# A change to a kernel

A Trainium2 kernel in raw Bass. Each change is traced through the code before it is run; then its result is given, and at the end why.

## The inputs

From the reference program:

~~~python
D_MODEL = 1024
BATCH = 1
SEQ = 256
DEPTH = 2
HEAD_DIM_ATTN = 64
N_HEADS_SB = 8
N_HEADS_DIL = 8
WIDTH_SB = N_HEADS_SB * HEAD_DIM_ATTN
WIDTH_DIL = N_HEADS_DIL * HEAD_DIM_ATTN
ATTN_WIDTH = WIDTH_SB + WIDTH_DIL
DIL_CONFIGS = ((128, 1), (512, 4), (2048, 16))
Q_BLOCK = 128
NUM_BUCKETS = 32
MAX_DISTANCE = 2048
N_HEADS_MLSTM = 8
HEAD_DIM_MLSTM = D_MODEL // N_HEADS_MLSTM
MLSTM_WIDTH = N_HEADS_MLSTM * HEAD_DIM_MLSTM
MLSTM_CHUNK = 128
CONV_WIDTH = 4
FORGET_BIAS_LO = 3.0
FORGET_BIAS_HI = 6.0
D_FF = 2816
N_EVEN = (DEPTH + 1) // 2
N_ODD = DEPTH // 2
EPS = 1e-6
N_EVEN_2 = (DEPTH + 1) // 2
N_ODD_2 = DEPTH // 2
HEAD_DIM = 64
NEG = -1e30
BIG = 1e30
NORM_EPS = 1e-6
N_BUCKETS = 32
MAX_DISTANCE_2 = 1024
N_BIAS_HEADS = 8
NSA_HEADS = 8
NSA_KV_HEADS = 2
NSA_GROUP = NSA_HEADS // NSA_KV_HEADS
CMP_LEN = 32
CMP_STRIDE = 16
CMP_HIDDEN = 256
SLC_BLOCK = 64
SLC_TOPN = 16
NSA_WINDOW = 512
NSA_QBLOCK = 128
MOBA_HEADS = 8
MOBA_BLOCK = 256
MOBA_TOPK = 3
MLA_HEADS = 4
def setup_inputs(seed=0):
    out = dict(first_inputs(seed))
    for name, value in second_inputs(seed + 1).items():
        if name != "x":
            out[name + "_2"] = value
    return out
def setup_inputs(seed=0):
    import zlib
    import numpy as np
    out = dict(_drawn_inputs(seed))
    spreads = {}
    factors = {'mlstm_head_g': 3.473,
     'rel_table_2': 3.129,
     'final_norm_2': 8.362,
     'norm_mix_2': 8.0,
     'norm_ffn_2': 3.498,
     'nsa_pos_k_2': 8.0,
     'nsa_pos_v_2': 8.0,
     'nsa_ck_w1_2': 4.53,
     'nsa_ck_w2_2': 5.074,
     'mla_q_norm_2': 8.0,
     'mla_kv_norm_2': 8.0,
     'mla_w_q_up_2': 3.111,
     'swa_sinks_2': 46.57}
    for name, (base, spread) in spreads.items():
        noise = np.random.default_rng([zlib.crc32(name.encode()), seed]).standard_normal(out[name].shape)
        drawn = base * np.exp(spread * noise) if base else spread * noise
        out[name] = jnp.asarray(drawn.astype(out[name].dtype))
    for name, factor in factors.items():
        out[name] = (out[name] * factor).astype(out[name].dtype)
    return out
~~~

## The kernel

This version passes the check below. Parts that the changes do not touch are left out, as marked.

~~~python
import math
from contextlib import ExitStack
import numpy as np
import concourse.bass as bass
from concourse import mybir
F32 = mybir.dt.float32
F32R = mybir.dt.float32r
ALU = mybir.AluOpType
ACT = mybir.ActivationFunctionType
AX = mybir.AxisListType
P = 128
T = 256
TT = T // P
D = 1024
KT = D // P
DH = 64
H = 8
FF = 2816
FC = FF // 256
E = 16
FE = 512
# ... lines 22 to 30 left out
MH = 4
VW = P + 1
# ... lines 33 to 38 stand in the diff
    log_part = 16 + (scaled * np.float32(16)).astype(np.int32)
    return np.where(d < 16, d, np.minimum(log_part, 31))
# ... lines 41 to 52 left out
C_IOTA = C_FLIP + P
# ... lines 54 to 56 left out
def shape_constants():
# ... lines 58 to 61 left out
    for at, mask in ((C_STICK, np.where(j > p, 0, NEG)), (C_MINCL, j >= p)):
# ... lines 63 to 85 left out
    rows = np.zeros((32, 5, W3), np.float32)
# ... lines 87 to 94 left out
def spread(ap, axis, n):
    dims = [list(x) for x in ap.ap]
    return bass.AP(ap.tensor, ap.offset, dims[:axis] + [[0, n]] + dims[axis:])
def build(nc, I, out):
    ctx = ExitStack()
    with ctx:
# ... lines 101 to 116 left out
        ccol = sb("ccol", [P, KT])
        bias_addr = -(-nc.sbuf_base // 32) * 32
        biasT = sb("biasT", [P, H, W3])
        big_addr = -(-nc.sbuf_base // 32) * 32
        big = sb("big", [P, 8192])
        wide_addr = -(-nc.sbuf_base // 32) * 32
# ... lines 123 to 128 stand in the diff
        small = sb("small", [P, 512])
        aux = sb("aux", [P, 1664])
# ... lines 131 to 134 left out
        psum = ctx.enter_context(nc.psum_tensor("psum", [P, 8, 512], F32))
        wh = [sb(f"wh{i}", [P, SLOT], F32R) for i in range(2)]
        wh += [nc.alloc_sbuf_tensor_at(f"wh{2 + i}", [P, SLOT], F32R, offset=wide_addr + 4 * SLOT * i) for i in range(2)]
# ... lines 138 to 143 stand in the diff
        rowbuf = nc.dram_tensor("bias_rows", (3, H, P, W3), F32, kind="Internal").ap()
        onerow = nc.dram_tensor("bias_row", (3, H, W3), F32, kind="Internal").ap()
        loaded = [sem(f"slot{i}_loaded") for i in range(RING)]
        piece_used = sem("piece_used")
        split = sem("piece_split")
        high = sem("high")
# ... lines 150 to 200 left out
        slots_set = sem("slots_set")
        slot_weights = sem("slot_weights")
        slot_weights_out = sem("slot_weights_out")
        gathered, gather_high, gather_low = sem("gathered"), sem("gather_high"), sem("gather_low")
        moe_gated, moe_hidden, moe_turned = sem("moe_gated"), sem("moe_hidden"), sem("moe_turned")
        moe_high, moe_low, moe_added = sem("moe_hidden_high"), sem("moe_hidden_low"), sem("moe_added")
        slots_turned, slots_kept = sem("slots_turned"), sem("slots_kept")
        y_high, y_low, returned = sem("y_high"), sem("y_low"), sem("y_returned")
        half_down, half_added = sem("last_half_down"), sem("last_half_added")
        half_high, half_low = sem("last_half_high"), sem("last_half_low")
# ... lines 211 to 213 left out
        def slot(n, shape):
            k, w = shape
            return ring[n % RING][:, 0:k * w].rearrange("p (k w) -> p k w", k=k)
# ... lines 217 to 235 left out
        GU, DN, GUM = (KT, 256), (2, D), (KT // 2, FE)
# ... lines 237 to 242 left out
        def parts(n, shape):
            k, w = shape
            return [b[:, 0:k * w].rearrange("p (k w) -> p k w", k=k) for b in (wh[n % PARTS], low[n % RING])]
# ... lines 246 to 251 left out
        def moe_index(which, q, half):
            if which == "d":
                return 4 + 6 * q + 4 + half if q < E - 1 else 6 * E - 2 + half
            return (0 if q == 0 else 4 + 6 * (q - 1)) + (2 if which == "u" else 0) + half
# ... lines 256 to 260 left out
        def block_of(q, w):
            return 5 * (q // 4) + w
# ... lines 263 to 289 left out
        M_PRE, M_V = 0, 4096
# ... lines 291 to 293 left out
        N_POS, N_U, N_GT, N_KCMP, N_CS, N_CPT, N_GV = 6656, 6720, 7232, 7360, 7392, 7648, 7904
# ... lines 295 to 300 left out
        def t2(at, scale=1.0):
# ... lines 302 to 337 left out
        PROJ_AT, at = {}, 0
# ... lines 339 to 385 left out
        at, steps = 0, 0
# ... lines 387 to 395 left out
        STAGES = []
# ... lines 397 to 449 left out
        for name, _, _ in STAGES:
# ... lines 451 to 481 left out
        def _(sp):
            def load(n, src, shape):
                if n >= RING:
                    sp.wait_ge(piece_used, n - RING + 1)
                sp.dma_start(slot(n, shape), src).then_inc(loaded[n % RING], 16)
            def chunked(n, source, chunks):
                def piece(which, c):
# ... lines 489 to 516 left out
        def _(pool):
# ... lines 518 to 537 left out
            def adaln(layer, first):
# ... lines 539 to 542 left out
                def load(j):
                    pool.dma_start(ada_w[j % 2], w[first + j // 4][j % 4]).then_inc(ada_in[j % 2], 16)
                def load_ada_bias(turn):
                    pool.dma_start(ada_bias, bias[first + turn]).then_inc(ada_bias_in, 16)
# ... lines 547 to 552 left out
                for j in range(rounds):
                    turn, r = j // 4, j % 4
                    q, total = q0 + turn, ada_sum[turn % 2]
# ... lines 556 to 558 left out
                    piece, n = ada_w[j % 2], 17 * q + 4 * r
# ... lines 560 to 565 left out
                    if r == 3:
                        pool.wait_ge(ada_bias_in, 16 * (q + 1))
                        step(17 * q + 17, total[0:1, :], total[0:1, :], ada_bias, ALU.add)
                        pool.dma_start(modpart[layer][first + turn], total).then_inc(ada_out, 16)
# ... lines 570 to 584 left out
            for s, (name, args, used) in enumerate(STAGES):
                if name == "setup":
# ... lines 587 to 590 left out
                    for i in range(3):
                        pool.dma_start(rowbuf[i], spread(onerow[i], 1, P)).then_inc(rows_out, 16)
# ... lines 593 to 633 left out
        PIECE0, n_piece, extra = [], 0, iter(())
# ... lines 635 to 637 left out
        for name, args, _ in STAGES:
            PIECE0.append(n_piece)
            SQ0.append(n_sq)
            n_piece += (3 * args[0] if name == "ffn" else 6 * E if name == "moe" else len(PROJ[args[0]]) if name == "project"
                        else 4 if name == "outproj" else raw_pieces(name, args))
            n_sq += 2 if name in ("norm", "final") or (name == "residual" and args[0] == "norm") else 0
        SPLIT0 = [PIECE0[s] - sum(raw_pieces(n, a) for n, a, _ in STAGES[:s])
# ... lines 645 to 650 stand in the diff
            if s >= len(STAGES) or STAGES[s][0] not in ("ffn", "project"):
                return []
            if STAGES[s][0] == "ffn":
                return [GU] * 2
            return [(KT, n) for n in WIDTHS[STAGES[s][1][0]][0:2]]
# ... lines 656 to 659 left out
        def wait_tile(eng, s, t):
            if t == 0:
                eng.wait_ge(tile_done, ran(s, "residual") + 1)
            elif STAGES[s - 1][0] == "moe":
                eng.wait_ge(returned, WINDOWS * ran(s, "moe"))
            else:
                eng.wait_ge(piece_used, PIECE0[s])
# ... lines 667 to 674 left out
            eng.wait_ge(gain_in[g % GAINBUFS], 16 * (g // GAINBUFS + 1))
        GB, UB = 4, 6
# ... lines 677 to 683 stand in the diff
        y_sum = [bias_cols[:, D * w:D * (w + 1)] if w < 3 else wide[:, :, :, :].rearrange("p a h w -> p (a h w)")
                 [:, 4096 + D * (w - 3):4096 + D * (w - 2)] for w in range(WINDOWS)]
        y_h, y_l = ([t[:, :, :].rearrange("p k t -> p (k t)")[:, D * i:D * (i + 1)] for i in range(2)] for t in (xh, xl))
        back = [nrmr[:, T * w:T * (w + 1)] for w in range(WINDOWS)]
        R_LOC, R_SLOTW, R_AFF = 800, 808, 900
        def gather_parts(part):
            if part == 0:
# ... lines 691 to 699 stand in the diff
        cv = big[:, M_PRE:M_PRE + 4096].rearrange("p (m t) -> p m t", t=T)
        conv_sum = [wide_flat[:, 4864 + T * i:4864 + T * (i + 1)] for i in range(2)]
# ... lines 702 to 712 left out
        def _(pe):
            def mm(out_, lhsT, rhs, start, stop, **kw):
                return pe.matmul(out_, lhsT, rhs, start=start, stop=stop, **kw)
            def piece_in(n):
                pe.wait_ge(loaded[n % RING], slot_count(n))
            def used(last, n):
                last.then_inc(piece_used, 1)
# ... lines 720 to 726 stand in the diff
                mm(out_, sh, ml, False, False)
                return mm(out_, sl, mh, False, last)
            def both(ap, *index):
                return [a[index] for a in ap]
# ... lines 731 to 739 left out
            def turn_pads():
                pe.wait_ge(setup_dve, 3)
                for i in range(2):
                    for t in range(TT):
                        lo, at = 383 - P * t, 32 * i + 8 * t
# ... lines 745 to 760 left out
            def ffn(s, k, chunks):
                n0 = PIECE0[s]
                c0, h0 = ffn_bases(k)
                steps = 3
                def gate_up_products(c):
                    if c >= 2:
                        pe.wait_ge(hidden, h0 + steps * (c - 1))
                    for which, bank in (("g", GB + c % 2), ("u", UB + c % 2)):
# ... lines 769 to 778 left out
                        last.then_inc(piece_used, 1)
                def down_products(c):
# ... lines 781 to 789 left out
                    if c < chunks - 1:
# ... lines 791 to 794 left out
                        last.then_inc(piece_used, 1)
                    else:
                        for t in range(TT):
# ... lines 798 to 800 left out
                            last.then_inc(tile_done if t == 0 else piece_used, 1)
# ... lines 802 to 806 left out
            def project(s, k, name):
                widths = WIDTHS[name]
                for j, pieces in enumerate(PROJ[name]):
# ... lines 810 to 828 left out
                    last.then_inc(piece_used, 1)
# ... lines 830 to 833 left out
            def outproj(s, k):
                for j in range(4):
# ... lines 836 to 845 left out
                    last.then_inc(piece_used, 1)
# ... lines 847 to 879 left out
            def soft_attention(s, k, names):
# ... lines 881 to 890 left out
                def turn_probs(name, p, side):
                    a = SOFT[name]
                    j, h = a["pair0"] + p, a["pair"](p)[side]
                    pe.wait_ge(expd, 4 * j + 2 * side + 2)
# ... lines 895 to 1096 left out
                mm(psum[:, 5, 8:12], ones, chosen[:, 1], False, True).then_inc(route_pe, 1)
            def gather(k, part):
# ... lines 1099 to 1108 stand in the diff
                        kt, w = per * j + i, width * P
                        for t in range(TT):
                            for rows in (rows_h, rows_l):
                                last = mm(psum[:, bank, i * w:(i + 1) * w], rows[:, t, kt * P:(kt + 1) * P],
                                          onehot[:, t, first:first + width, :].rearrange("p w j -> p (w j)"),
# ... lines 1114 to 1121 left out
            def moe(s, k, layer):
                n0, b0, a0 = PIECE0[s], BLOCKS * k, (BLOCKS - 1) * k
                def gate_up(q):
# ... lines 1125 to 1138 stand in the diff
                                    if q == 0:
                                        pe.wait_ge(slot_weights_out, k + 1)
                                    if before(q, w) >= 0:
# ... lines 1142 to 1170 stand in the diff
                                pe.wait_ge(moe_low, b0 + block_of(q, w) + 1)
                                if before(q, w) >= 0:
                                    pe.wait_ge(moe_added, a0 + before(q, w) + 1)
# ... lines 1174 to 1179 stand in the diff
                                                 both(piece, slice(0, P), i, slice(side * 512, (side + 1) * 512)),
                                                 f == 0, f == 3)
                        last.then_inc(piece_used, 1)
                def turn_hidden(q):
# ... lines 1184 to 1190 stand in the diff
                    pe.wait_ge(moe_gated, b0 + 2)
                    pe.wait_ge(moe_low, b0 + 2)
                    pe.wait_ge(moe_added, a0 + 2)
                    for w in range(WINDOWS):
                        for t in range(TT):
                            at = T * w + P * t
                            last = pe.transpose(psum[:, at // 512, at % 512:at % 512 + P],
                                                onehot[:, t, w, :].bitcast(F32), ident)
# ... lines 1199 to 1211 stand in the diff
                    if w == 0:
                        pe.wait_ge(slots_kept, k + 1)
                        pe.wait_ge(moe_added, a0 + 17)
                    for t in range(TT):
                        for side in range(2):
# ... lines 1217 to 1250 left out
        def _(act):
# ... lines 1252 to 1256 left out
            def high_part(n, shape):
                act.wait_ge(loaded[n % RING], slot_count(n))
                if n >= PARTS:
                    act.wait_ge(piece_used, n - PARTS + 1)
                w = shape[0] * shape[1]
                act.activation(wh[n % PARTS][:, 0:w], ring[n % RING][:, 0:w], ACT.Copy).then_inc(high, 1)
# ... lines 1263 to 1265 left out
            def setup(s, k):
# ... lines 1267 to 1269 left out
                act.activation(small[:, S_R:S_R + 8], small[:, S_R:S_R + 8], ACT.Silu).then_inc(setup_act, 1)
# ... lines 1271 to 1273 left out
            def norm(s, k, m):
                if s == 0:
                    act.wait_ge(x_in, 16)
                for t in range(TT):
# ... lines 1278 to 1280 left out
                    root_mean(stat[:, t:t + 1], D).then_inc(squared, 1)
# ... lines 1282 to 1287 left out
            def ffn(s, k, chunks):
                n0 = PIECE0[s]
                c0, h0 = ffn_bases(k)
# ... lines 1291 to 1293 left out
                def silu_of_gate(c):
                    act.wait_ge(piece_used, chunk_piece(n0, "g", c, chunks) + 1)
                    if c >= 2:
                        act.wait_ge(hidden, h0 + n * (c - 1))
                    act.activation(hT[c % 2][:, :, :], psum[:, GB + c % 2, :].rearrange("p (f t) -> p f t", f=2),
                                   ACT.Silu).then_inc(gated, 1)
# ... lines 1300 to 1308 left out
            def early_highs(s):
                for j, shape in enumerate(early_after(s)):
                    high_part(PIECE0[s + 1] + j, shape)
            def moe(s, k, layer):
# ... lines 1313 to 1319 stand in the diff
                    for j, bank in enumerate(banks):
                        act.wait_ge(gathered, gather_count(k, part, j))
                        act.activation(hi[:, per * j:per * (j + 1), :],
                                       psum[:, bank, :].rearrange("p (k t) -> p k t", k=per), ACT.Copy)\
                            .then_inc(gather_high, 1)
                def silu_of(q):
                    act.wait_ge(piece_used, n0 + moe_index("g", q, 1) + 1)
# ... lines 1327 to 1334 stand in the diff
                        if q >= 1:
                            act.wait_ge(piece_used, n0 + moe_index("d", q - 1, 1) + 1)
                        act.activation(hh[w == 1][:, :, :].rearrange("p f t -> p (f t)"), psum[:, UA[w == 1], :],
                                       ACT.Copy).then_inc(moe_high, 1)
# ... lines 1339 to 1343 left out
                def outputs_high(w):
                    act.wait_ge(moe_added, a0 + 15 + w + 1)
                    if w >= 2:
                        act.wait_ge(returned, WINDOWS * k + w - 1)
                    act.activation(y_h[w % 2], y_sum[w], ACT.Copy).then_inc(y_high, 1)
# ... lines 1349 to 1351 left out
                for m, which, q, half in order_:
# ... lines 1353 to 1358 left out
                    if which == "u" and half == 1 and q == E - 1:
                        outputs_high(2)
                    if q == 0 and which == "u" and half == 1:
# ... lines 1362 to 1368 stand in the diff
                outputs_high(3)
# ... lines 1370 to 1376 stand in the diff
                widths = WIDTHS[name]
                act.wait_ge(ada_out, 16 * {"attn": 3, "mlstm": 9}.get(name, 12))
                for j, pieces in enumerate(PROJ[name]):
                    if j + 2 < len(widths):
                        high_part(PIECE0[s] + j + 2, (KT, widths[j + 2]))
                    act.wait_ge(piece_used, PIECE0[s] + j + 1)
# ... lines 1383 to 1413 left out
            def gates(j):
# ... lines 1415 to 1423 left out
                if j in (6, 8, 10, 12):
                    g = j // 2 - 3
                    act.wait_ge(gates_dve, 8 + 16 * (g + 1))
                    part = big[:, M_PRE + 1024 * g:M_PRE + 1024 * (g + 1)]
# ... lines 1428 to 1432 left out
            def residual(s, k, kind, coef):
                if kind == "norm":
                    for t in range(TT):
# ... lines 1436 to 1439 left out
                        root_mean(stat[:, t:t + 1], D, halved=coef == 0.5).then_inc(squared, 1)
# ... lines 1441 to 1459 left out
            def soft_attention(s, k, names):
                run = pairs_of(names)
                for i, (name, p) in enumerate(run):
# ... lines 1463 to 1465 left out
                    for h in a["pair"](p):
                        for t, (lo, hi) in ((1, (P, W3)), (0, (0, P))):
                            nmx, total = (small[:, a[c] + 2 * h + t:a[c] + 2 * h + t + 1] for c in ("nmx", "sum"))
                            act.activation(wide[:, 0, h, lo:hi], wide[:, 0, h, lo:hi], ACT.Exp, bias=nmx,
                                           accum_out=total).then_inc(expd, 1)
# ... lines 1471 to 1474 left out
                    if names == EVEN_RUN and i == 2:
                        act.wait_ge(piece_used, PIECE0[s] + 4)
# ... lines 1477 to 1510 left out
            def latent(s, k):
# ... lines 1512 to 1520 left out
                act.wait_ge(piece_used, n + 1)
# ... lines 1522 to 1526 left out
                act.wait_ge(piece_used, n + 2)
# ... lines 1528 to 1535 left out
            def router(s, k):
# ... lines 1537 to 1539 left out
                act.activation(route[0:E, R_AFF:R_AFF + T], psum[0:E, 0, 0:T], ACT.Sigmoid).then_inc(route_act, 1)
# ... lines 1541 to 1557 left out
        def _(dve):
# ... lines 1559 to 1566 left out
            def tt(out_, a, b, op):
                return dve.tensor_tensor(out_, a, b, op)
# ... lines 1569 to 1636 left out
            def turn(s, k):
                for q in range(4):
                    f = 4 * (q % 2)
                    place = (slice(0, P), slice(f, f + 4), slice((q // 2) * P, (q // 2 + 1) * P))
                    dve.wait_ge(turn_high, 4 * k + q + 1)
# ... lines 1642 to 1648 stand in the diff
            def outproj(s, k):
                for j in range(len(early(s)), 4):
                    low_part(s, PIECE0[s] + j, GU)
# ... lines 1652 to 1661 left out
            def ffn(s, k, chunks):
                n0 = PIECE0[s]
                c0, h0 = ffn_bases(k)
                n = 3
                def hidden_features(c):
                    h, v = hT[c % 2][:, :, :], h0 + n * c
                    up = psum[:, UB + c % 2, :].rearrange("p (f t) -> p f t", f=2)
                    dve.wait_ge(gated, c0 + c + 1)
                    dve.wait_ge(piece_used, chunk_piece(n0, "u", c, chunks) + 1)
                    tt(h, h, up, ALU.mult).then_inc(hidden, 1)
                    dve.wait_ge(hidden, v + 1)
                    if c >= 2:
                        dve.wait_ge(piece_used, chunk_piece(n0, "d", c - 2, chunks) + 1)
                    dve.tensor_copy(hh[c % 2][:, :, :], h).then_inc(hidden, 1)
                    dve.wait_ge(hidden, v + 2)
                    tt(hl[c % 2][:, :, :], h, hh[c % 2][:, :, :].bitcast(F32), ALU.subtract).then_inc(hidden, 1)
# ... lines 1678 to 1688 left out
            def moe(s, k, layer):
                n0, b0, a0 = PIECE0[s], BLOCKS * k, (BLOCKS - 1) * k
# ... lines 1691 to 1697 stand in the diff
                    for j, bank in enumerate(banks):
                        dve.wait_ge(gather_high, gather_count(k, part, j))
                        to = slice(per * j, per * (j + 1))
                        tt(lo[:, to, :], psum[:, bank, :].rearrange("p (k t) -> p k t", k=per),
                           hi[:, to, :].bitcast(F32), ALU.subtract).then_inc(gather_low, 1)
                def weighted_hidden(q):
# ... lines 1704 to 1728 stand in the diff
                gather_rests(0)
                low_of(0)
                dve.wait_ge(slot_weights, k + 1)
                mark(dve.tensor_copy(weight, psum[:, 5, 16:16 + 4 * WINDOWS]), slot_weights_out, k + 1)
                for m in range(1, PARTS):
                    low_of(m)
                for m, which, q, half in order_:
                    if which == "u" and half == 1:
                        weighted_hidden(q)
# ... lines 1738 to 1744 stand in the diff
                        outputs_low(1)
                    if q == E - 1 and which == "u" and half == 1:
                        outputs_low(2)
                    if which == "d" and half == 1:
                        if q + 1 < E:
                            hidden_low(q + 1)
                            add_outputs(q)
                    if which == "d" and half == 1 and q == E - 2:
                        outputs_low(3)
                        early_lows(s)
# ... lines 1755 to 1766 stand in the diff
            def residual(s, k, kind, coef):
                g = GAIN0[s]
# ... lines 1769 to 1795 left out
            def stick(s, k):
                for p in range(H // 2):
                    dve.wait_ge(stick_pe, p + 1)
                    for lo, hi, bank in ((0, T, p % 2), (T, W3, 6 + p % 2)):
                        tt(wide[:, 0, 2 * p:2 * p + 2, lo:hi],
                           psum[:, bank, 0:2 * (hi - lo)].rearrange("p (h w) -> p h w", h=2),
                           spread(const[:, C_STICK + lo:C_STICK + hi], 1, 2), ALU.add).then_inc(stick_dve, 1)
# ... lines 1803 to 1838 left out
            def scaled_values(name):
# ... lines 1840 to 1844 left out
                if a["pad"] is not None:
                    total = small[:, a["pad"] + 16:a["pad"] + 32].rearrange("p (t h) -> p h t", t=TT)
# ... lines 1847 to 1853 left out
                for t in range(TT):
# ... lines 1855 to 1859 left out
                    else:
                        part = wide_flat[:, 3072 + 512 * t:3584 + 512 * t].rearrange("p (h w) -> p h w", h=heads)
                        link(tt(part, y, f, ALU.mult))
                        dve.wait_ge(scaled, 2 * a["index"])
                        tt(o, o, part, ALU.add).then_inc(scaled, 1)
# ... lines 1865 to 1986 left out
            def blocks(i):
                at = (N_KC, N_VC)[i]
                for v in range(2):
                    for odd in range(2):
                        p0 = 64 * v
                        part = big[p0:p0 + 64, at + odd:at + odd + 1]
# ... lines 1993 to 1996 left out
            def compressed(i):
# ... lines 1998 to 2005 left out
                if i == 4:
                    dve.wait_ge(comp_pe, 3)
                    for v in range(2):
                        rows, at = slice(64 * v, 64 * v + 64), N_KCMP + 16 * v
                        dve.tensor_copy(big[rows, at:at + NCMP], psum[rows, 7, 0:NCMP]).then_inc(comp_dve, 1)
                    tt(vblock.rearrange("p (h w) -> p h w", h=H), spread(psum[:, 7, 64:128], 1, H),
                       spread(const[:, C_BLOCK:C_BLOCK + H], 2, 64), ALU.mult).then_inc(comp_dve, 1)
                if i == 5:
                    dve.wait_ge(cmp_pe, 1)
                    ps = psum[:, 7, 0:256].rearrange("p (g t v n) -> p g t v n", g=4, t=TT, v=2)
                    for v in range(2):
                        heads = slice(4 * v, 4 * v + 4)
                        for t, n in ((0, 7), (1, NCMP)):
                            lo = P * t + 31
# ... lines 2020 to 2024 left out
                    tt(cS, cS, spread(mx, 3, 16), ALU.subtract).then_inc(cmp_dve, 1)
# ... lines 2026 to 2033 left out
                if i in (8, 9):
                    t = i - 8
                    part = wide_flat[:, 3072 + 512 * t:3584 + 512 * t].rearrange("p (h w) -> p h w", h=H)
# ... lines 2037 to 2084 left out
            def router(s, k):
# ... lines 2086 to 2095 left out
                total = at(672, 2)
# ... lines 2097 to 2132 left out
            def place_slots(k, at, ranks, chosen):
                counted = at(688, 3, 4)
                position, pgt, peq = at(704, 1, 4), at(712, 1, 4, 4), at(728, 1, 4, 4)
                first, more, mine = at(764, 4), at(768, 4), at(772, 2, 4)
                seat, seats = at(780, 2), at(784, 2, 5)
                found, groups = at(832, 4, 4), at(848, 4)
                iota = const[:, C_IOTA:C_IOTA + P]
# ... lines 2140 to 2148 left out
                link(dve.scalar_tensor_tensor(out=first, in0=place, scalar=float(P), in1=more,
                                              op0=ALU.mult, op1=ALU.add))
                link(tt(mine, counted[:, 0:2, :], spread(first, 1, TT), ALU.add))
                link(tt(mine, mine, chosen, ALU.mult))
                link(dve.tensor_reduce(seat, mine, AX.X, ALU.add))
# ... lines 2154 to 2161 stand in the diff
                   "outproj": outproj, "residual": residual, "stick": stick, "soft": soft_attention,
                   "mlstm": mlstm, "latent": latent, "router": router, "final": final}
            dve.wait_ge(const_in, 16)
            dve.wait_ge(x_in, 16)
            for s, (name, args, _) in enumerate(STAGES):
# ... lines 2167 to 2181 left out
    I = {name: nc.dram_tensor(f"in_{name}", a.shape, F32, kind="ExternalInput").ap() for name, a in arrays.items()}
# ... lines 2183 to 2186 left out
~~~

## The check

Each version is built for the chip and then run in the instruction-level simulator with its race detector on. The run must end, and the outputs must be finite and agree with the reference within bounds. A version can fail by a data race, a semaphore race, a deadlock, NaN or inf, wrong values, a read of memory that it has not written, or a refusal by the build. The simulator fills memory that was never written with NaN and refuses most reads of bytes that still belong to an earlier tile. The race detector takes semaphore waits and drains, with what follows from them, as order. Queue order serves between TensorE's matmuls and transposes, except in the row-tile case below; on another engine it does not order a compute instruction's write after an earlier compute instruction's read, whatever the distance. It also counts as data races, when nothing orders them, two engines on one PSUM bank and 32-partition quadrant, reads included; two matmuls from different row tiles of one tiling mode into one bank and quadrant; and two Pool instructions in which different Q7 cores both read or both write the same 16 partitions, the cores being counted from each operand's start partition. A wait on an engine's compute instruction covers its earlier compute instructions. Most reads of SBUF or PSUM bytes last written under another tensor's name are refused, padding included.

## Change 1, to the kernel above

~~~diff
--- before.py
+++ after.py
@@ -33,6 +33,7 @@
 WINDOWS = 5
 SLOTS_ALL = WINDOWS * P
 BLOCKS = 20
+HALF = P // 2
 def bucket_table(max_distance, distances):
     d = np.maximum(distances, 0)
     scaled = np.log(np.maximum(d, 1).astype(np.float32) / np.float32(16)) / np.float32(math.log(max_distance / 16))
@@ -123,6 +124,7 @@
         wide = sb("wide", [P, 2, H, W3])
         sq_addr = -(-nc.sbuf_base // 32) * 32
         hT = [sb(f"hT{i}", [P, 2, T]) for i in range(2)]
+        hh_addr = -(-nc.sbuf_base // 32) * 32
         hh = [sb(f"hh{i}", [P, 2, T], F32R) for i in range(2)]
         hl = [sb(f"hl{i}", [P, 2, T], F32R) for i in range(2)]
         PT = [sb(f"PT{i}", [P, W3]) for i in range(2)]
@@ -138,6 +140,7 @@
         bigr = nc.alloc_sbuf_tensor_at("bigr", [P, 8192], F32R, offset=big_addr)
         biasr = nc.alloc_sbuf_tensor_at("biasr", [P, TT, D], F32R, offset=bias_addr)
         tailr = nc.alloc_sbuf_tensor_at("tailr", [P, TT, D], F32R, offset=wide_addr + 8 * SLOT)
+        small_hidden = nc.alloc_sbuf_tensor_at("small_hidden", [P, 2 * T], F32, offset=hh_addr)
         sq = nc.alloc_sbuf_tensor_at("squares", [P, D], F32, offset=sq_addr)
         nrmr = nc.alloc_sbuf_tensor_at("nrmr", [P, TT * D], F32R, offset=nrm_addr)
         modpart = nc.dram_tensor("adaln_parts", (2, 6, P, D), F32, kind="Internal").ap()
@@ -645,6 +648,12 @@
                   for s in range(len(STAGES))]
         SPREAD0 = [sum(a[0] in ("ada", "gate") for n, a, _ in STAGES[:s] if n in ("norm", "residual"))
                    for s in range(len(STAGES))]
+        def unsplit(q):
+            return q % 4 == 3
+        def unsplit_until(n):
+            return sum(PIECE0[s] + moe_index(which, q, half) <= n
+                       for s, (name, _, _) in enumerate(STAGES) if name == "moe"
+                       for q in range(E) if unsplit(q) for which in "gud" for half in range(2))
         def early(s):
             if s < len(STAGES) and STAGES[s][0] == "outproj":
                 return [GU] * max(0, 2 - PIECE0[s] % PARTS)
@@ -677,7 +686,7 @@
         route = aux
         GA, UA, YA = (4, 0), (5, 1), (6, 2)
         x23 = [bigr[:, 2048 * i:2048 * (i + 1)].rearrange("p (k t) -> p k t", k=KT) for i in range(2)]
-        x4 = [bigr[:, 4096 + 1024 * i:5120 + 1024 * i].rearrange("p (k t) -> p k t", k=KT) for i in range(2)]
+        x4 = big[:, 4096:5120].rearrange("p (k t) -> p k t", k=KT)
         onehot = bigr[:, 6144:6144 + 2 * SLOTS_ALL].rearrange("p (t w j) -> p t w j", t=TT, j=P)
         rows_h, rows_l = biasr, tailr
         bias_cols = biasT[:, :, :].rearrange("p h w -> p (h w)")
@@ -691,9 +700,9 @@
                 return (xh, xl), 0, 2, (2, 3, 6, 7), 2
             if part == 1:
                 return x23, 2, 2, (2, 3, 6, 7), 2
-            return x4, 4, 1, (4, 0), 4
+            return (x4, None), 4, 1, (4, 0), 4
         def window_x(w, kt):
-            (hi, lo), first, _, _, _ = gather_parts(0 if w < 2 else 1 if w < 4 else 2)
+            (hi, lo), first, _, _, _ = gather_parts(0 if w < 2 else 1)
             return [a[:, kt, (w - first) * P:(w - first + 1) * P] for a in (hi, lo)]
         def gather_count(k, part, j):
             return 10 * k + (0, 4, 8)[part] + j + 1
@@ -720,7 +729,7 @@
                 pe.wait_ge(piece_used, n + 1)
                 pe.nop().then_inc(split, 1)
             def split_in(n):
-                pe.wait_ge(split, n + 1)
+                pe.wait_ge(split, n + 1 - unsplit_until(n))
             def three(out_, stationary, moving, first, last):
                 (sh, sl), (mh, ml) = stationary, moving
                 mm(out_, sh, mh, first, False)
@@ -1099,10 +1108,10 @@
                 _, first, width, banks, per = gather_parts(part)
                 if part == 0:
                     pe.wait_ge(rows_low, 2 * k + 2)
-                    pe.wait_ge(slots_set, 2 * k + 2)
+                    pe.wait_ge(slots_set, 4 * k + 4)
                 for j, bank in enumerate(banks):
                     if part == 1:
-                        pe.wait_ge(gather_low, gather_count(k, 0, j))
+                        pe.wait_ge(gather_low, 8 * k + j + 1)
                     elif part == 2:
                         pe.wait_ge(moe_gated, BLOCKS * k + 2)
                     for i in range(per):
@@ -1125,14 +1134,20 @@
                     for which, banks in (("g", GA), ("u", UA)):
                         for half in range(2):
                             n = n0 + moe_index(which, q, half)
-                            split_in(n)
+                            if unsplit(q):
+                                piece_in(n)
+                            else:
+                                split_in(n)
                             piece = parts(n, GUM)
                             for w in windows_of(q):
                                 if half == 0 and which == "g":
                                     if q == 0:
-                                        pe.wait_ge(gather_low, gather_count(k, 0, 3))
-                                    elif q in (1, 3):
-                                        pe.wait_ge(gather_low, gather_count(k, 2, q // 2))
+                                        pe.wait_ge(gather_low, 8 * k + 4)
+                                    elif q == 1:
+                                        pe.wait_ge(gather_low, 8 * k + 8)
+                                        pe.wait_ge(gather_high, gather_count(k, 2, 0))
+                                    elif q == 3:
+                                        pe.wait_ge(gather_high, gather_count(k, 2, 1))
                                     if before(q, w) >= 0:
                                         pe.wait_ge(moe_gated, b0 + before(q, w) + 1)
                                 if half == 0 and which == "u":
@@ -1142,29 +1157,42 @@
                                         pe.wait_ge(moe_low, b0 + before(q, w) + 1)
                                 for i in range(KT // 2):
                                     kt = i + half * KT // 2
-                                    last = three(psum[:, banks[w == 1], :], window_x(w, kt),
-                                                 both(piece, slice(0, P), i, slice(0, FE)), kt == 0, kt == KT - 1)
+                                    if w < 4:
+                                        last = three(psum[:, banks[w == 1], :], window_x(w, kt),
+                                                     both(piece, slice(0, P), i, slice(0, FE)), kt == 0, kt == KT - 1)
+                                    else:
+                                        for c in range(2):
+                                            seats = slice(HALF * c, HALF * (c + 1))
+                                            last = mm(psum[seats, banks[0], 0:256], x4[:, kt, seats],
+                                                      slot(n, GUM)[:, i, 256 * c:256 * (c + 1)], kt == 0, kt == KT - 1)
                             last.then_inc(piece_used, 1)
                 def last_down():
                     q, w = E - 1, WINDOWS - 1
-                    n, h = n0 + moe_index("d", q, 0), [a[0][:, :, :].rearrange("p f t -> p (f t)") for a in (hh, hl)]
+                    n, h = n0 + moe_index("d", q, 0), small_hidden
                     pe.wait_ge(moe_low, b0 + BLOCKS)
                     pe.wait_ge(moe_added, a0 + BLOCKS - 1)
+                    for part in range(2):
+                        for f in range(4):
+                            if part == 0:
+                                piece_in(n + f // 2)
+                            last = small_down(h, slot(n + f // 2, DN), f, slice(256 * part, 256 * (part + 1)), YA[0] + part)
+                            if part == 1 and f % 2:
+                                last.then_inc(piece_used, 1)
+                        if part == 0:
+                            last.then_inc(half_down, 1)
+                def small_down(h, piece, f, at, bank):
+                    c0 = f % 2 * P + f // 2 * HALF
                     for side in range(2):
-                        for f in range(4):
-                            if side == 0:
-                                split_in(n + f // 2)
-                            last = three(psum[:, YA[0] + side, :], both(h, slice(0, P), slice(f * P, (f + 1) * P)),
-                                         both(parts(n + f // 2, DN), slice(0, P), f % 2,
-                                              slice(side * 512, (side + 1) * 512)), f == 0, f == 3)
-                            if side == 1 and f % 2:
-                                last.then_inc(piece_used, 1)
-                        if side == 0:
-                            last.then_inc(half_down, 1)
+                        last = mm(psum[HALF * side:HALF * (side + 1), bank, at], h[:, c0:c0 + HALF],
+                                  piece[:, f % 2, 512 * side + at.start:512 * side + at.stop], f == 0, f == 3)
+                    return last
                 def down(q):
                     for half in range(2):
                         n = n0 + moe_index("d", q, half)
-                        split_in(n)
+                        if unsplit(q):
+                            piece_in(n)
+                        else:
+                            split_in(n)
                         piece = parts(n, DN)
                         for w in windows_of(q):
                             if half == 0:
@@ -1174,6 +1202,9 @@
                             h = [a[w == 1][:, :, :].rearrange("p f t -> p (f t)") for a in (hh, hl)]
                             for i in range(2):
                                 f = 2 * half + i
+                                if w == 4:
+                                    last = small_down(small_hidden, slot(n, DN), f, slice(0, 512), YA[0])
+                                    continue
                                 for side in range(2):
                                     last = three(psum[:, YA[w == 1] + side, :],
                                                  both(h, slice(0, P), slice(f * P, (f + 1) * P)),
@@ -1184,7 +1215,7 @@
                     for w in windows_of(q):
                         pe.wait_ge(moe_hidden, b0 + block_of(q, w) + 1)
                         h = hT[w == 1][:, :, :].rearrange("p f t -> p (f t)")
-                        for f in range(4):
+                        for f in range(4 if w < 4 else 2):
                             last = pe.transpose(psum[:, UA[w == 1], f * P:(f + 1) * P], h[:, f * P:(f + 1) * P], ident)
                         last.then_inc(moe_turned, 1)
                 def turn_slots():
@@ -1199,13 +1230,16 @@
                     last.then_inc(slots_turned, 1)
                 def give_back_last():
                     w = WINDOWS - 1
-                    for side in range(2):
-                        pe.wait_ge(half_low, 2 * k + side + 1)
+                    for part in range(2):
+                        pe.wait_ge(half_low, 2 * k + part + 1)
+                        at = slice(256 * part, 256 * (part + 1))
                         for t in range(TT):
                             for i, y in enumerate((y_h, y_l)):
-                                last = mm(psum[:, 2 * t + side, :], back[w][:, t * P:(t + 1) * P],
-                                          y[w % 2][:, side * 512:(side + 1) * 512], False, i == 1)
-                            if side == 1:
+                                for side in range(2):
+                                    rows = slice(HALF * side, HALF * (side + 1))
+                                    last = mm(psum[:, 2 * t + side, at], back[w][rows, t * P:(t + 1) * P],
+                                              y[w % 2][rows, at], False, part == 1 and i == 1)
+                            if part == 1:
                                 last.then_inc(tile_done if t == 0 else returned, 1)
                 def give_back(w):
                     pe.wait_ge(y_low, (WINDOWS - 1) * k + w + 1)
@@ -1313,7 +1347,7 @@
                 n0, b0, a0 = PIECE0[s], BLOCKS * k, (BLOCKS - 1) * k
                 order_ = moe_order()
                 def high_of(m):
-                    if m < len(order_):
+                    if m < len(order_) and not unsplit(order_[m][2]):
                         high_part(n0 + m, DN if order_[m][1] == "d" else GUM)
                 def gather_copies(part):
                     (hi, _), _, width, banks, per = gather_parts(part)
@@ -1327,8 +1361,9 @@
                     for w in windows_of(q):
                         if before(q, w) >= 0:
                             act.wait_ge(moe_turned, b0 + before(q, w) + 1)
-                        act.activation(hT[w == 1][:, :, :].rearrange("p f t -> p (f t)"), psum[:, GA[w == 1], :],
-                                       ACT.Silu).then_inc(moe_gated, 1)
+                        n = FE if w < 4 else FE // 2
+                        act.activation(hT[w == 1][:, :, :].rearrange("p f t -> p (f t)")[:, 0:n],
+                                       psum[:, GA[w == 1], 0:n], ACT.Silu).then_inc(moe_gated, 1)
                 def hidden_high(q):
                     for w in windows_of(q):
                         act.wait_ge(moe_turned, b0 + block_of(q, w) + 1)
@@ -1362,7 +1397,7 @@
                         gather_copies(1)
                         gather_copies(2)
                         hidden_high(0)
-                    if which == "d" and half == 1 and q + 1 < E:
+                    if which == "d" and half == 1 and q + 1 < E and not unsplit(q + 1):
                         hidden_high(q + 1)
                         if q + 1 == 2:
                             keep_slots()
@@ -1370,7 +1405,7 @@
                 early_highs(s)
                 act.wait_ge(returned, WINDOWS * k + 3)
                 for side in range(2):
-                    at = slice(512 * side, 512 * side + 512)
+                    at = slice(256 * side, 256 * side + 256)
                     act.wait_ge(half_added, 2 * k + side + 1)
                     act.activation(y_h[0][:, at], y_sum[WINDOWS - 1][:, at], ACT.Copy).then_inc(half_high, 1)
             def project(s, k, name):
@@ -1642,7 +1677,7 @@
                     tt(xl[place], psum[:, q, :].rearrange("p (a b) -> p a b", a=4), xh[place].bitcast(F32),
                        ALU.subtract).then_inc(turn_low, 1)
             def low_part(s, n, shape):
-                dve.wait_ge(high, SPLIT0[s] + n - PIECE0[s] + 1)
+                dve.wait_ge(high, SPLIT0[s] + n - PIECE0[s] + 1 - unsplit_until(n))
                 w = shape[0] * shape[1]
                 tt(low[n % RING][:, 0:w], ring[n % RING][:, 0:w], wh[n % PARTS][:, 0:w].bitcast(F32), ALU.subtract)\
                     .then_inc(split, 1)
@@ -1691,7 +1726,7 @@
                 order_ = moe_order()
                 weight = route[:, R_SLOTW:R_SLOTW + 4 * WINDOWS]
                 def low_of(m):
-                    if m < len(order_):
+                    if m < len(order_) and not unsplit(order_[m][2]):
                         low_part(s, n0 + m, DN if order_[m][1] == "d" else GUM)
                 def gather_rests(part):
                     (hi, lo), _, width, banks, per = gather_parts(part)
@@ -1704,25 +1739,32 @@
                     dve.wait_ge(piece_used, n0 + moe_index("u", q, 1) + 1)
                     for w in windows_of(q):
                         i = 4 * w + q // 4
-                        h = hT[w == 1][:, :, :].rearrange("p f t -> p (f t)")
+                        n = FE if w < 4 else FE // 2
+                        h = hT[w == 1][:, :, :].rearrange("p f t -> p (f t)")[:, 0:n]
                         dve.wait_ge(moe_gated, b0 + block_of(q, w) + 1)
-                        dve.scalar_tensor_tensor(out=h, in0=h, scalar=weight[:, i:i + 1], in1=psum[:, UA[w == 1], :],
+                        dve.scalar_tensor_tensor(out=h, in0=h, scalar=weight[:, i:i + 1], in1=psum[:, UA[w == 1], 0:n],
                                                  op0=ALU.mult, op1=ALU.mult).then_inc(moe_hidden, 1)
                 def hidden_low(q):
                     for w in windows_of(q):
+                        if w == 4:
+                            dve.wait_ge(moe_turned, b0 + block_of(q, w) + 1)
+                            dve.wait_ge(piece_used, n0 + moe_index("d", q - 1, 1) + 1)
+                            dve.tensor_copy(small_hidden[:, 0:FE // 2], psum[:, UA[0], 0:FE // 2]).then_inc(moe_low, 1)
+                            continue
                         hi, lo = (a[w == 1][:, :, :].rearrange("p f t -> p (f t)") for a in (hh, hl))
-                        dve.wait_ge(moe_high, b0 + block_of(q, w) + 1)
+                        dve.wait_ge(moe_high, (BLOCKS - 4) * k + 4 * (q // 4) + w + 1)
                         tt(lo, psum[:, UA[w == 1], :], hi.bitcast(F32), ALU.subtract).then_inc(moe_low, 1)
                 def add_outputs(q):
                     dve.wait_ge(piece_used, n0 + moe_index("d", q, 1) + 1)
                     for w in windows_of(q):
                         b = YA[w == 1]
-                        y = psum[:, b:b + 2, :].rearrange("p b n -> p (b n)")
+                        n = D if w < 4 else D // 2
+                        y, total = psum[:, b:b + 2, :].rearrange("p b n -> p (b n)")[:, 0:n], y_sum[w][:, 0:n]
                         if q < 4:
-                            dve.tensor_copy(y_sum[w], y).then_inc(moe_added, 1)
+                            dve.tensor_copy(total, y).then_inc(moe_added, 1)
                         else:
                             dve.wait_ge(moe_added, a0 + block_of(q - 4, w) + 1)
-                            tt(y_sum[w], y_sum[w], y, ALU.add).then_inc(moe_added, 1)
+                            tt(total, total, y, ALU.add).then_inc(moe_added, 1)
                 def outputs_low(w):
                     dve.wait_ge(y_high, (WINDOWS - 1) * k + w + 1)
                     tt(y_l[w % 2], y_sum[w], y_h[w % 2].bitcast(F32), ALU.subtract).then_inc(y_low, 1)
@@ -1738,7 +1780,6 @@
                     low_of(m + PARTS)
                     if q == 0 and which == "u" and half == 1:
                         gather_rests(1)
-                        gather_rests(2)
                         hidden_low(0)
                     if q == E - 2 and which == "u" and half == 1:
                         outputs_low(0)
@@ -1755,12 +1796,12 @@
                 total, w = y_sum[WINDOWS - 1], WINDOWS - 1
                 dve.wait_ge(moe_added, a0 + block_of(E - 5, w) + 1)
                 for side in range(2):
-                    at = slice(512 * side, 512 * side + 512)
+                    at = slice(256 * side, 256 * side + 256)
                     if side == 0:
                         dve.wait_ge(half_down, k + 1)
                     else:
                         dve.wait_ge(piece_used, n0 + 6 * E)
-                    tt(total[:, at], total[:, at], psum[:, YA[0] + side, :], ALU.add).then_inc(half_added, 1)
+                    tt(total[:, at], total[:, at], psum[:, YA[0] + side, at], ALU.add).then_inc(half_added, 1)
                     dve.wait_ge(half_high, 2 * k + side + 1)
                     ins = tt(y_l[0][:, at], total[:, at], y_h[0][:, at].bitcast(F32), ALU.subtract)
                     ins.then_inc(half_low, 1)
@@ -2154,8 +2195,10 @@
                 link(dve.scalar_tensor_tensor(out=seats, in0=spread(iota[:, 0:WINDOWS], 1, TT), scalar=-float(P),
                                               in1=spread(seat, 2, WINDOWS), op0=ALU.mult, op1=ALU.add))
                 for t in range(TT):
-                    tt(onehot[:, t], spread(iota, 1, WINDOWS), spread(seats[:, t], 2, P), ALU.is_equal)\
+                    tt(onehot[:, t, 0:4], spread(iota, 1, 4), spread(seats[:, t, 0:4], 2, P), ALU.is_equal)\
                         .then_inc(slots_set, 1)
+                    tt(onehot[:, t, 4].rearrange("p (h j) -> p h j", h=2), spread(iota[:, 0:HALF], 1, 2),
+                       spread(spread(seats[:, t, 4], 1, HALF), 1, 2), ALU.is_equal).then_inc(slots_set, 1)
             def final(s, k):
                 norm(s, k, None)
             fns = {"setup": setup, "norm": norm, "turn": turn, "ffn": ffn, "moe": moe, "project": project,
~~~

### Trace

**Step 1. The hunks in order.**
- `HALF = 64`.
- `hh_addr` records the address of `hh[0]`.
- `small_hidden`, an F32 tensor [128, 512], is laid over `hh[0]`.
- `unsplit(q)` holds for q = 3, 7, 11, 15; `unsplit_until(n)` counts such pieces up to n.
- `x4` becomes one F32 view, `big[:, 4096:5120]`, under the name `big` instead of `bigr`.
- `gather_parts(2)` returns `(x4, None)`; `window_x` drops part 2.
- `split_in` waits on `split` less the unsplit count.
- PE `gather`: `slots_set` goes to 4k+4, `gather_low` to 8k+j+1.
- PE `gate_up`: window 4 uses plain F32 matmuls into `psum[seats, banks[0], 0:256]`, with new waits.
- PE `last_down`, new `small_down`, `down`: stationary `small_hidden`, banks 6 and 7.
- PE `turn_hidden`: two transposes for window 4.
- PE `give_back_last`: K = 64 rows, banks `2 * t + side`, columns `at`.
- ACT: `high_of` and `hidden_high` skip unsplit experts; Silu and final copies narrow to 256 columns.
- DVE: `low_part` count, `low_of` skip, `weighted_hidden` 256 columns, `hidden_low` copy into `small_hidden`, `moe_high` count, `add_outputs` 512 columns, `gather_rests(2)` removed, final halves 256 columns.
- DVE `place_slots`: two `is_equal` per t; window 4 holds 64 seats twice.

**Step 2. Counts.** `windows_of` and `before` are in lines left out. `block_of = 5 * (q // 4) + w` and `moe_high` at `4 * (q // 4) + w + 1` fit q%4 = 0, 1, 2, 3 serving windows {0,1}, 2, 3, 4.
- `slots_set`: 2 tiles × 2 increments = 4 per layer, as `4 * k + 4` expects.
- `gather_low`: parts 0 and 1 give 4 + 4 = 8, so `8 * k + 8` is the last. `gather_high` still counts 10.
- `moe_high`: 16 per layer; q = 4, w = 0 waits for 5, the fifth copy.
- `moe_low`: the w = 4 copy still increments, giving 20.
- `split`: q = 3 has g and u at m = 16..19 and d at 20, 21. For m = 22 the wait is 23 − 6 = 17, and m = 0..15 and 22 are seventeen splits. For q = 15, g at 88 and d at 94, 95 are all skipped.
- `pe.nop().then_inc(split, 1)` keeps raw pieces in the count; they are unchanged.

The counts agree.

**Step 3. Is `x4` written before it is read, and under the same name?** ACT `gather_copies(2)` writes `hi[:, 0:4]` and `hi[:, 4:8]` through `big`, and PE reads through `big`. PE at q = 3 waits on `gather_count(k, 2, 1)` = 10k+10, the last copy. Bank 4 is reused at q = 1, behind the wait 10k+9, and bank 0 by `turn_slots` at q = 2, behind its wait on `moe_low` for b0 + 2. Both are ordered.

**Step 4. `small_hidden` over `hh[0]`.** DVE writes columns 0:256 after `piece_used` of d(q−1, 1), the last PE read of `hh[0]`. `small_down` reads c0 = 0, 128, 64, 192, each 64 wide, so at most column 256. ACT's next `hidden_high(q + 1)` waits on d(q, 1) and rewrites all 512 columns under `hh0`. The read of bank 5 waits on `moe_turned`. No stale name is read.

**Step 5. Layout of the hidden tile.** Partition 64c + j, column n holds feature 256c + n of seat j. Transpose f' puts column 128f' + p at partition p, column 128f' + 64c + j. Feature block f = 2c + f' therefore starts at `f % 2 * P + f // 2 * HALF`, which is c0. The output has partition 64·side + j and column n for model column 512·side + n. `give_back_last` takes the same rows of `back[4]`, which holds the seats twice. The layout is consistent.

**Step 6. Accumulation flags.** In `gate_up` and `small_down` the two groups of a bank sit on partitions 0–63 and 64–127. The Trainium skill, "PSUM — Partial Sum Buffer", states that groups in different quadrants of one bank are independent. `last_down` uses bank 6 with columns 0:256 for part 0 and bank 7 with 256:512 for part 1, matching the DVE's `psum[:, YA[0] + side, at]`. No bits are cleared wrongly.

**Step 7. Row tiles inside `give_back_last`.** Side 0 reads partitions 0–63 and writes banks 0 and 2; side 1 reads 64–127 and writes banks 1 and 3. The order for t = 0 is bank 0 (row 0), bank 1 (row 64), bank 0, bank 1. Each bank receives one row position only from the 64-row mode. The earlier `give_back` matmuls are full-array, a different tiling mode, so the bank rule for row tiles is not met.

**Step 8. Does `tile_done` cover both row tiles?** The increment sits on `last`, the side-1 matmul into bank 1; the bank 0 matmul of side 0 is from another row tile. The check says queue order does not serve across row tiles of one tiling mode in one bank and quadrant, which raises the question. It also says a wait on an engine's compute instruction covers its earlier compute instructions. The Trainium skill, "TensorE: Matmul & The Clock Gate", states that matmuls start and end in program order, so one increment on the last tile is sound. The reader of banks 0 and 1 is covered.

**Step 9. Seat capacity.** Window 4 now matches `iota[0:64]` only, where 128 seats matched before. A token whose `seat` − 512 is 64 or more gets an all-zero one-hot and loses the output of both its experts. The ranking that orders windows by load is in lines left out (2140–2148). Each token has two seats (`seat = at(780, 2)` is per tile t, one seat per token), and 256 tokens spread over four places. The place with windows {0,1} has 256 seats and the others 128, 128 and now 64. If places are sorted by load, the smallest of four holds at most 256/4 = 64. The capacities 256, 128 and 128 fit the sorted bounds 256, 128 and 85, so 64 fits the same bound.

**Step 10. Operands and ring reuse.** `slot(n, GUM)` comes from `ring`, whose dtype is in lines left out. `low_part` reads it uncast beside `wh.bitcast(F32)`, which points to F32, matching `x4` and `small_hidden`. Outputs start at partition 0 or 64. `piece_used` still rises once per piece, so `load` and `high_part` keep their slot waits; for n = 22, `piece_used ≥ 23 − PARTS` lies behind it on PE. Skipping `hidden_high(q + 1)` leaves `keep_slots` at q + 1 = 2 intact. `spread(seats[:, t, 4], ...)` presumes a one-dimensional pattern, giving [128, 2, 64].

**Step 11. ACT and DVE on bank 5.** With ACT's copy gone for window 4, only DVE reads bank 5 after the transposes. The next u matmuls wait on `moe_low` of `before`. The `y_sum` and `y_h` columns read at the end, 0:512, are all written: at q = 3 by the copy, and by the two final halves.

**Step 12. Weighing.** No printed line shows a certain fault. The possible ones, in order: a detector complaint on the new 64-row matmuls or a dropped ACT wait, a refusal of the K = 64 float32r matmuls or of the new F32 matmuls, and wrong values from seat overflow or from `weight` on partitions 64–127. That last is supplied by unseen lines, though the doubled one-hot would fill both halves. The riskiest access is the read of bank 0 after the row-tiled `give_back_last`, closed by `last.then_inc(tile_done if t == 0 else returned, 1)`. The forecast is a pass.

Verdict before the run: it passes the check (chance of passing: 62 in 100).

### Result

The version passed the check. It also gave the right result on a Trainium2 chip.

## Why change 1 passed

A near version failed with a data race:

~~~text
PsumBankConflict: PSUM bank conflict (core 0): DVE READ(psum) and the earlier PE WRITE(psum) both use PSUM bank 6, partitions 0-31, and nothing orders them: the earlier instruction is PE instruction #10028 and engine DVE is only synchronized with PE instructions through #10021.
Prior Instruction I-12729 :  PE Matmult out=[dt.float32@psum_set+3328:[[4096, 64], [1, 256]]] in=[dt.float32@ring4_set+1280:[[2048, 128], [1, 256]], dt.float32@small_hidden_59_set+192:[[512, 128], [1, 64]]] start_tensor_calc=False stop_tensor_calc=True tile_size=(128, 64) tile_position=(0, 0) 
[cut]
~~~

From that version to this one (the hunks that bear on the fault; 2 others are left out):

~~~diff
--- before.py
+++ after.py
@@ -1176,13 +1176,13 @@
                             if part == 0:
                                 piece_in(n + f // 2)
-                            last = small_down(h, slot(n + f // 2, DN), f, slice(256 * part, 256 * (part + 1)))
+                            last = small_down(h, slot(n + f // 2, DN), f, slice(256 * part, 256 * (part + 1)), YA[0] + part)
                             if part == 1 and f % 2:
                                 last.then_inc(piece_used, 1)
                         if part == 0:
                             last.then_inc(half_down, 1)
-                def small_down(h, piece, f, at):
+                def small_down(h, piece, f, at, bank):
                     c0 = f % 2 * P + f // 2 * HALF
                     for side in range(2):
-                        last = mm(psum[HALF * side:HALF * (side + 1), YA[0], at], h[:, c0:c0 + HALF],
+                        last = mm(psum[HALF * side:HALF * (side + 1), bank, at], h[:, c0:c0 + HALF],
                                   piece[:, f % 2, 512 * side + at.start:512 * side + at.stop], f == 0, f == 3)
                     return last
@@ -1802,5 +1802,5 @@
                     else:
                         dve.wait_ge(piece_used, n0 + 6 * E)
-                    tt(total[:, at], total[:, at], psum[:, YA[0], at], ALU.add).then_inc(half_added, 1)
+                    tt(total[:, at], total[:, at], psum[:, YA[0] + side, at], ALU.add).then_inc(half_added, 1)
                     dve.wait_ge(half_high, 2 * k + side + 1)
                     ins = tt(y_l[0][:, at], total[:, at], y_h[0][:, at].bitcast(F32), ALU.subtract)
~~~

The weakest place is the end of the last expert. `last_down` runs in two parts, and PE raises `half_down` after part 0 so that DVE can add the first 256 columns while PE computes part 1.

In the near version `small_down` wrote both parts to `YA[0]`, bank 6, in columns 0:256 and 256:512. DVE's first add waits only on `half_down`, so its read of bank 6 stood unordered against the part 1 matmuls. The message shows this: the prior matmul writes offset 3328 = 6 × 512 + 256 with `small_hidden` offset 192, which is `f` = 3, side 0, part 1. DVE was synchronized only through #10021, and the write is #10028, the seventh matmul of part 1.

The rule comes from the check and from the Trainium skill, "PSUM — Partial Sum Buffer": two engines on one bank and quadrant collide even on disjoint columns, raising an error and giving readers wrong data.

Here PE passes `YA[0] + part` as the bank and DVE reads `psum[:, YA[0] + side, at]`. Part 1 lands in bank 7 while DVE reads bank 6, and DVE reads bank 7 only after `dve.wait_ge(piece_used, n0 + 6 * E)`. The kernel before the change had the same split through `YA[0] + side`.

The trace in hindsight. Step 6 held the deciding fact, bank 6 for part 0 and bank 7 for part 1, but tested it only for layout and accumulation bits, not for DVE reading after `half_down` while PE still writes. Step 12 named another access as riskiest.

Step 9 says "Each token has two seats" and then one seat per token; `seat` has one entry per tile `t`, so one seat. Step 2 misplaces the down pieces of q = 3: `moe_index("d", 3, half)` is 4 + 18 + 4 + half, so 26 and 27, while 20 and 21 are the split down pieces of q = 2. For m = 22 the wait is therefore 23 − 4 = 19, met by m = 0..15, 20, 21 and 22, not 17; the counts still agree. The numbers of steps 5 and 7 hold on a recount.

Steps 2, 9 and 10 rested on left-out lines: `windows_of`, the ranking of windows, the dtype of `ring`. The message shows `ring4` as float32. The pass settles the build, the row-tiled matmuls and seat capacity for these inputs.

To carry over. When a change moves an output split from PSUM banks to column ranges and a semaphore releases a reader after the first part, check that the later parts write a different bank or quadrant from the one being read, or are ordered after that read; disjoint columns give no protection.
